# A change to a kernel

A Trainium2 kernel in raw Bass. Each change is traced through the code before it is run; then its result is given, and at the end why.

## The inputs

From the reference program:

~~~python
D_MODEL = 1024
BATCH = 1
SEQ = 256
DEPTH = 2
CTX_LEN = 256
GRID_W = 64
HEAD_DIM = 64
ROPE_THETA = 10000.0
EPS = 1e-6
NEG_INF = -1e30
D_FF = 2816
N_BRANCH = 4
BRANCH_W = 256
WA_Q_HEADS = 4
WA_KV_HEADS = 2
WA_WINDOW = 128
WA_BLOCK = 128
NA_HEADS = 4
NA_ROWS = 8
NA_COLS = 16
NA_QCOLS = 16
NA_KCOLS = 32
GA_Q_HEADS = 4
GA_KV_HEADS = 2
GA_BLOCK = 128
SSM_HEADS = 4
SSM_HEAD_DIM = 64
SSM_GROUPS = 2
SSM_STATE = 128
SSM_CONV = 5
SSM_CHUNK = 128
SSM_INNER = SSM_HEADS * SSM_HEAD_DIM
SSM_CONV_CH = SSM_INNER + 2 * SSM_GROUPS * SSM_STATE
IN_SIZES = (WA_Q_HEADS * HEAD_DIM, WA_KV_HEADS * HEAD_DIM, WA_KV_HEADS * HEAD_DIM,
            NA_HEADS * HEAD_DIM, NA_HEADS * HEAD_DIM, NA_HEADS * HEAD_DIM,
            GA_Q_HEADS * HEAD_DIM, GA_KV_HEADS * HEAD_DIM, GA_KV_HEADS * HEAD_DIM,
            SSM_INNER, SSM_CONV_CH, 2 * SSM_HEADS,
            N_BRANCH * D_MODEL)
kernel_name = 'hybrid_flow_backbone'
~~~

The reference program's inputs, by name, type and shape:

~~~text
x: float32 [1, 256, 1024]
c: float32 [1, 1024]
ctx: float32 [1, 256, 1024]
c_ctx: float32 [1024]
w_mod: float32 [2, 1024, 9216]
b_mod: float32 [2, 9216]
norm_ffn1: float32 [2, 1024]
ffn1_w_gate: float32 [2, 1024, 2816]
ffn1_w_up: float32 [2, 1024, 2816]
ffn1_w_down: float32 [2, 2816, 1024]
norm_mix: float32 [2, 1024]
w_in: float32 [2, 1024, 6920]
b_gate: float32 [2, 4096]
attn_sink: float32 [2, 4]
na_rpb: float32 [2, 4, 15, 31]
qk_norm_q: float32 [2, 64]
qk_norm_k: float32 [2, 64]
ssm_conv_w: float32 [2, 5, 768]
ssm_conv_b: float32 [2, 768]
ssm_dt_bias: float32 [2, 2, 4]
ssm_a_log: float32 [2, 2, 4]
ssm_d: float32 [2, 4]
ssm_norm: float32 [2, 256]
w_branch: float32 [2, 4, 256, 1024]
w_out: float32 [2, 1024, 1024]
norm_ffn2: float32 [2, 1024]
ffn2_w_gate: float32 [2, 1024, 2816]
ffn2_w_up: float32 [2, 1024, 2816]
ffn2_w_down: float32 [2, 2816, 1024]
final_norm: float32 [1024]
~~~

## The kernel

This version passes the check below. Parts that the changes do not touch are left out, as marked.

~~~python
# ... lines 1 to 4 stand in the diff
F32 = mybir.dt.float32
F32R = mybir.dt.float32r
ALU = mybir.AluOpType
ACT = mybir.ActivationFunctionType
AX_X = mybir.AxisListType.X
P = 128
LAYERS = 2
D = 1024
DC = D // P
LAT, CTX = 256, 256
TOK = LAT + CTX
# ... lines 16 to 20 left out
SCALE = HD ** -0.5
# ... lines 22 to 26 left out
MOD_CHUNKS = 9 * DC
AQ, AK, AV, BQ, BK, BV, CQ, CK, CV, Z, XS, SB_, SC_ = 0, 2, 3, 4, 6, 8, 10, 12, 13, 14, 16, 18, 20
# ... lines 29 to 93 left out
class Signal:
# ... lines 95 to 97 left out
    def done(self, ins, step=None):
        ins.then_inc(self.sem, self.by)
        self.count += self.by
        self.values[self.name, step] = self.count
    def mark(self, step):
        self.values[self.name, step] = self.count
    def wait(self, eng, step):
        eng.wait_ge(self.sem, self.values.get((self.name, step), self.by))
class Unit:
    def __init__(self, kind, rows, dmas):
        self.kind, self.rows, self.dmas = kind, rows, dmas
SLOTS = 4
SLOT_ROWS = 8
PARTS = [(0, 8), (8, 8), (16, 6)]
MOD_FIRST = 16
# ... lines 113 to 123 stand in the diff
        first[name] = len(units)
        units.extend(Unit(kind, rows, dmas) for _ in range(n))
    for l in range(LAYERS):
        if l == 0:
            stage("mod", MOD_FIRST, "mod", DC)
        for ffn in (1, 2):
            if ffn == 2:
                stage(("in", l), IN_CHUNKS, "product", DC)
                stage(("gates", l), EARLY, "product", DC)
                for d in range(DC):
                    if d + AHEAD < DC:
                        stage(("gate", l, d + AHEAD), 1, "product", DC)
                    stage(("branch", l, d), 1, "product", DC)
                stage(("out", l), DC, "product", DC)
# ... lines 138 to 145 stand in the diff
    for u, unit in enumerate(units):
        unit.slot = u % SLOTS
        count[unit.slot] += 16 * unit.dmas
        unit.loaded = count[unit.slot]
        unit.product = products
        products += unit.kind == "product"
    return units, first
def build(nc, values, x, c, ctx_tokens, c_ctx, w_mod, b_mod, norm_ffn1, ffn1_w_gate, ffn1_w_up, ffn1_w_down,
# ... lines 154 to 156 left out
    units, first = plan_units()
    product_units = [u for u, unit in enumerate(units) if unit.kind == "product"]
    ffn_weights = {1: (ffn1_w_gate, ffn1_w_up, ffn1_w_down), 2: (ffn2_w_gate, ffn2_w_up, ffn2_w_down)}
    with ExitStack() as ctx:
        def sb(name, shape, dt=F32, where=ctx):
            return where.enter_context(nc.sbuf_tensor(name, shape, dt))
        def signal(name, by=1):
            return Signal(nc, ctx, name, values, by)
        X = sb("X", [P, DC, TOK])
# ... lines 166 to 175 left out
        cact = sb("cact", [P, DC, 32])
        mod_row = sb("mod_row", [P, TOK])
        mod = sb("mod", [P, MOD_CHUNKS, 2])
# ... lines 179 to 182 left out
        spread_odd = sb("spread_odd", [P, 2, TOK])
        gstage = sb("gstage", [P, 2, TOK])
# ... lines 185 to 191 left out
        gatev = sb("gatev", [P, 3, DC, 2])
# ... lines 193 to 203 left out
        wdt_hi = sb("wdt_hi", [P, DC, 8], F32R)
        wdt_lo = sb("wdt_lo", [P, DC, 8], F32R)
# ... lines 206 to 211 stand in the diff
                K = sb("K", [P, 14, TOK], F32, mixer)
                v_tok = sb("v_tok", [P, 4, 4 * P], F32, mixer)
# ... lines 214 to 218 left out
        with ExitStack() as region:
# ... lines 220 to 225 left out
        cum_rows = nc.dram_tensor("cum_rows", (LAYERS, 8, TOK), F32, kind="Internal").ap()
        gate_rows = nc.dram_tensor("gate_rows", (LAYERS, STORED, P, TOK), F32, kind="Internal").ap()
        mod_rows = nc.dram_tensor("mod_rows", (LAYERS, 2, 4, MOD_CHUNKS * P), F32, kind="Internal").ap()
        bank = [ctx.enter_context(nc.psum_tensor(f"bank{b}", [P, TOK], F32)) for b in range(8)]
        def const(name):
            lo, hi = CONST_COLS[name]
            return cst[:, lo:hi]
        def chunk(c):
            return Q[:, QCHUNKS.index(c)] if c in QCHUNKS else K[:, KCHUNKS.index(c)]
        loaded = [ctx.enter_context(nc.semaphore(f"loaded{s}")) for s in range(SLOTS)]
        unit_done = ctx.enter_context(nc.semaphore("unit_done"))
# ... lines 237 to 242 left out
        inner_lo_made = ctx.enter_context(nc.semaphore("inner_lo_made"))
# ... lines 244 to 249 stand in the diff
        const_loads = signal("const_loads", 16)
# ... lines 251 to 259 left out
        vectors = signal("vectors")
# ... lines 261 to 294 left out
        merged = signal("merged")
# ... lines 296 to 301 left out
        y_made = signal("y_made")
# ... lines 303 to 327 left out
        def gates_at(last_layer, t):
            per = 2 if last_layer else 1
# ... lines 330 to 339 left out
        def gate_bank(idx, n):
            at = (idx % 2) * LAT if n == LAT else 0
# ... lines 342 to 375 left out
        TURN_AT = 5
        def next_norm(l, name):
# ... lines 378 to 381 left out
            if name == (2, 2):
                return ((l + 1, 1), TOK) if l + 1 < LAYERS else (("final", 0), LAT)
# ... lines 384 to 394 stand in the diff
                v = w[l].rearrange("(c p) n -> p c n", p=P)
                if rows is not None:
                    v = v[:, row0:row0 + rows, :]
                return v[:, :, bass.ds(col, P)]
            def load(u, i, per, *sources):
                unit = units[u]
                if u >= SLOTS or not isinstance(i, int):
                    old = units[u - SLOTS + per[0]]
                    if old.kind == "mod":
                        sp.wait_ge(unit_done, u - SLOTS + 1 + i * per[0])
                    else:
                        sp.wait_ge(lo_made, old.product - per[1] + 1 + i * per[1])
                for rows, src in sources:
                    sp.dma_start(raw[unit.slot][:, rows[0]:rows[1], :], src).then_inc(loaded[unit.slot], 16)
            def stage(u0, n, source):
                for j in range(SLOTS):
                    load(u0 + j, 0, (0, 0), *source(j))
                turns = (n - SLOTS) // SLOTS
# ... lines 413 to 420 left out
            for l in range(LAYERS):
                if l == 0:
                    stage(first["mod"], MOD_FIRST, lambda j: [((0, DC), columns(w_mod, 0, j * P))])
                for ffn in (1, 2):
                    wg, wu, wd = ffn_weights[ffn]
                    if ffn == 2:
                        for pos, col in enumerate(IN_ORDER):
                            load(first["in", l] + pos, 0, (0, 0), ((0, DC), columns(w_in, l, col * P)))
                        def gate_load(u, k, d):
                            load(u, 0, (0, 0), ((0, DC), columns(w_in, l, GATE_COL + k * D + d * P)))
                        for idx in range(EARLY):
                            gate_load(first["gates", l] + idx, idx // DC, idx % DC)
                        for d in range(DC):
                            if d + AHEAD < DC:
                                gate_load(first["gate", l, d + AHEAD], 3, d + AHEAD)
                            load(first["branch", l, d], 0, (0, 0),
                                 ((0, DC), w_branch[l].rearrange("k (c p) n -> p (k c) n", p=P)[:, :, d * P:(d + 1) * P]))
# ... lines 438 to 456 stand in the diff
                out_stored.done(sp.dma_start(out[0, t * P:(t + 1) * P, :], out_rows[:, t, :]), t)
            out_stored.wait(sp, 1)
        def split_hi(act, n, i=0, per=(0, 0)):
            if n >= len(product_units):
                return
            unit = units[product_units[n]]
            act.wait_ge(loaded[unit.slot], unit.loaded + i * (16 * unit.dmas * per[0] // SLOTS))
            if n >= 2:
                act.wait_ge(hi_used, n - 1 + i * per[1])
                act.wait_ge(lo_made, n - 1 + i * per[1])
            act.activation(w_hi[n % 2][:, 0:unit.rows, :], raw[unit.slot][:, 0:unit.rows, :], ACT.Copy).then_inc(hi_made, 1)
        def split_lo(dve, n, i=0, per=(0, 0)):
# ... lines 469 to 471 left out
            dve.wait_ge(hi_made, n + 1 + i * per[1])
            if n >= 2:
                dve.wait_ge(unit_done, product_units[n - 2] + 1 + i * per[0])
            dve.tensor_tensor(w_lo[n % 2][:, 0:unit.rows, :], raw[unit.slot][:, 0:unit.rows, :],
                              w_hi[n % 2][:, 0:unit.rows, :].bitcast(F32), ALU.subtract).then_inc(lo_made, 1)
        def turns(eng, n_turns, body):
            body(0)
            if n_turns > 2:
                with eng.Fori(1, n_turns - 1) as i:
# ... lines 481 to 499 stand in the diff
                unit = units[u]
                s = unit.product % 2
                pe.wait_ge(hi_made, unit.product + 1 + i * per[1])
                for psum, row0, rows, rhs, before in terms:
                    for k in range(rows):
                        if before:
                            before(k)
                        hi, lo = rhs(k)
                        pe.matmul(psum, w_hi[s][:, row0 + k, :], hi, start=(k == 0), stop=False)
                        mm = pe.matmul(psum, w_hi[s][:, row0 + k, :], lo, start=False, stop=False)
                mm.then_inc(hi_used, 1)
                pe.wait_ge(lo_made, unit.product + 1 + i * per[1])
                for psum, row0, rows, rhs, _ in terms:
                    for k in range(rows):
                        mm = pe.matmul(psum, w_lo[s][:, row0 + k, :], rhs(k)[0], start=False, stop=(k == rows - 1))
                mm.then_inc(unit_done, 1)
            def hi_pass(u, psum, n):
                unit = units[u]
                s = unit.product % 2
                pe.wait_ge(hi_made, unit.product + 1)
# ... lines 520 to 523 left out
            def lo_pass(u, psum, n):
                unit = units[u]
                s = unit.product % 2
                pe.wait_ge(lo_made, unit.product + 1)
                for k in range(DC):
                    mm = pe.matmul(psum, w_lo[s][:, k, :], h_hi[:, k, 0:n], start=False, stop=(k == DC - 1))
                mm.then_inc(unit_done, 1)
            def branch_product(l, d, n):
# ... lines 532 to 534 left out
                pe.wait_ge(hi_made, unit.product + 1)
                pe.wait_ge(lo_made, unit.product + 1)
                if d > 0 and d != 6:
                    merged.wait(pe, (l, d - 1 if d < 7 else 5))
                for k in range(4):
                    psum = branch_bank(d, k)[:, 0:n]
                    for c in range(2):
                        if d == 0:
                            y_made.wait(pe, (l, 2 * k + c))
                        row = w_hi[s][:, 2 * k + c, :]
# ... lines 545 to 552 left out
                mm.then_inc(unit_done, 1)
            def first_pair(a, b, n, key, between=None):
                for u, i, per in (a, b):
                    pe.wait_ge(lo_made, units[u].product + 1 + i * per[1])
                for step in range(DC + 2):
                    for which, ((u, _, _), k) in enumerate(((a, step), (b, step - 2))):
                        if not 0 <= k < DC:
                            continue
                        if which == 0:
                            h_made.wait(pe, (*key, k))
                        s = units[u].product % 2
                        psum, hi, lo = bank[which][:, 0:n], h_hi[:, k, 0:n], h_lo[:, k, 0:n]
                        pe.matmul(psum, w_hi[s][:, k, :], hi, start=(k == 0), stop=False)
                        mm = pe.matmul(psum, w_hi[s][:, k, :], lo, start=False, stop=False)
                        if k == DC - 1:
                            mm.then_inc(hi_used, 1)
                        mm = pe.matmul(psum, w_lo[s][:, k, :], hi, start=False, stop=(k == DC - 1))
                        if k == DC - 1:
                            mm.then_inc(unit_done, 1)
                            if which == 0 and between:
                                between()
            def h_rhs(n):
                return lambda k: (h_hi[:, k, 0:n], h_lo[:, k, 0:n])
# ... lines 576 to 581 left out
            def modulation(u, i, per, j, m):
                unit = units[u]
                pe.wait_ge(loaded[unit.slot], unit.loaded + i * (16 * per[0] // SLOTS))
                if j == 0 and m is not None:
                    pe.wait_ge(mod_copied, m)
                for k in range(DC):
                    rows = slice(32 * (k % 4), 32 * (k % 4) + 32)
                    mm = pe.matmul(bank[7][rows, j * P:(j + 1) * P], cact[:, k, :], raw[unit.slot][:, k, :],
                                   start=(k < 4), stop=(k >= 4))
                mm.then_inc(unit_done, 1)
            def turn_modulation(l, portion):
# ... lines 593 to 636 stand in the diff
                u0, a0 = first["down", l, ffn, part], add_first[l, (ffn, part)]
                rows = PARTS[part][1]
                last = inner_first[l, ffn, part] + rows
                for d in range(DC):
                    if a0 + d >= 2:
# ... lines 642 to 647 stand in the diff
                    n = in_tokens(l, NORMED[i])
                    if i > 0:
                        act_read.wait(pe, (l, "qk", i - 1))
                    squares.wait(pe, (l, "qk", i))
                    mm = pe.matmul(bank[5][:, 0:n], const("blockones"), wa[:, i % 2, 0:n], start=True, stop=True)
                elif step == "rope":
# ... lines 654 to 656 left out
                    if c in NORMED:
                        prepared.wait(pe, (l, "qk", NORMED.index(c)))
# ... lines 659 to 717 left out
            for l in range(LAYERS):
# ... lines 719 to 741 left out
                for pos, c in enumerate(IN_ORDER):
                    if pos >= 4:
                        projected.wait(pe, (l, IN_ORDER[pos - 4]))
                    if pos == 0:
                        const_loads.wait(pe, "all")
                        pe.wait_ge(inner_made, inner_first[l, 1, 2] + PARTS[2][1])
# ... lines 748 to 780 left out
                def mix(job):
                    br, i, st, _ = tasks[2 * job]
# ... lines 783 to 847 left out
                for d in range(DC):
                    pe.wait_ge(added, a0 + d - 1)
                    if d == 0:
                        merged.wait(pe, (l, 6))
                    product(u0 + d, 0, (0, 0), (bank[4 + d % 2][:, 0:n], 0, DC, h_rhs(n),
                                                (lambda k: h_made.wait(pe, (l, "merged", k))) if d == 0 else None))
# ... lines 854 to 866 left out
        def _(act):
# ... lines 868 to 871 left out
            def root(key, psum_signal, step, psum, dst, scale):
                psum_signal.wait(act, step)
# ... lines 874 to 880 stand in the diff
                        cols = slice(st * LAT, (st + 1) * LAT)
                        ins = act.activation(h_hi[:, k, cols], wa[:, k % 2, cols], ACT.Identity,
                                             bias=mod[:, 3 * mod_i * DC + k, st:st + 1])
                    h_hi_made.done(ins, (l, which, k))
# ... lines 885 to 902 stand in the diff
                        if j % 2 == 1:
                            act.wait_ge(inner_made, i * 2 + (c + 1))
                            act.activation(inner_hi[:, bass.ds(i * 2 + j // 2, 1), 0:n], wb[:, (j // 2) % 2:(j // 2) % 2 + 1, 0:n],
                                           ACT.Copy).then_inc(inner_hi_made, 1)
                turns(act, PARTS[part][1] // 2, body)
            def copy_modulation(done, m):
                act.wait_ge(unit_done, done)
                if not (isinstance(m, int) and m == 0):
                    act.wait_ge(mod_stored, m * 32)
                act.activation(mod_row[:, :], bank[7][:, :], ACT.Copy).then_inc(mod_copied, 1)
# ... lines 913 to 973 left out
            for l in range(LAYERS):
                last_layer = l == LAYERS - 1
                if l == 0:
                    for i in range(MOD_FIRST // 4):
                        copy_modulation(first["mod"] + 4 + i * 4, i)
                        if i == 1:
                            pe_start.wait(act, "packs")
# ... lines 981 to 1003 left out
                for pos, c in enumerate(IN_ORDER):
                    n = in_tokens(l, c)
                    split_hi(act, units[u0 + pos].product + 2)
                    act.wait_ge(unit_done, u0 + pos + 1)
# ... lines 1008 to 1023 left out
                def open_gate(idx, written, psum):
                    k, d = idx // DC, idx % DC
                    act.wait_ge(unit_done, written + 1)
# ... lines 1027 to 1030 left out
                    else:
# ... lines 1032 to 1035 left out
                        if d >= 4:
                            merged.wait(act, (l, d - 4))
# ... lines 1038 to 1078 left out
                def store_y(job):
                    br, i, st, _ = tasks[2 * job]
# ... lines 1081 to 1119 left out
                def split_merged(k):
                    merged.wait(act, (l, k))
                    if k == 0:
                        act.wait_ge(unit_done, first["gate", l, DC - 1] + 1)
# ... lines 1124 to 1139 left out
            for t in range(2):
                for half in range(2):
                    pe_start.wait(act, ("out", t, half))
                    ins = act.activation(out_rows[:, t, half * 512:(half + 1) * 512], bank[2 * t + half][:, :], ACT.Copy)
                    start_copied.done(ins, ("out", t))
        @block.vector
        def _(dve):
# ... lines 1147 to 1161 left out
            def norm_block(l, which, n, mod_i):
# ... lines 1163 to 1165 left out
                for k in range(DC + 1):
                    if k < DC:
# ... lines 1168 to 1170 left out
                        for st in streams(n):
                            cols = slice(st * LAT, (st + 1) * LAT)
                            ins = dve.scalar_tensor_tensor(out=wa[:, k % 2, cols], in0=X[:, k, cols], scalar=gain[:, mod_i, k, st:st + 1],
                                                           in1=rstd[:, cols], op0=ALU.mult, op1=ALU.mult)
                        normed.done(ins, (l, which, k))
                    if k >= 1:
# ... lines 1177 to 1179 left out
                        for st in streams(n):
                            cols = slice(st * LAT, (st + 1) * LAT)
                            ins = dve.scalar_tensor_tensor(out=h_lo[:, j, cols], in0=wa[:, j % 2, cols],
                                                           scalar=mod[:, 3 * mod_i * DC + j, st:st + 1],
                                                           in1=h_hi[:, j, cols].bitcast(F32), op0=ALU.add, op1=ALU.subtract)
                        h_made.done(ins, (l, which, j))
# ... lines 1186 to 1201 stand in the diff
                            dve.tensor_tensor(wb[:, b, 0:n], bank[j][:, 0:n], wa[:, b, 0:n], ALU.mult).then_inc(inner_made, 1)
                        if j % 2 == 1:
                            dve.wait_ge(inner_hi_made, i * 2 + (c + 1))
# ... lines 1205 to 1211 stand in the diff
                    split_lo(dve, units[u0 + d].product + 2)
                    if norm_key and d > 0:
                        add_square(norm_key, norm_n, d - 1)
                    for args in next_modulation(l, name, d):
                        modulation_vectors(*args)
                    dve.wait_ge(unit_done, u0 + d + 1)
                    for st in streams(n):
                        cols = slice(st * LAT, (st + 1) * LAT)
# ... lines 1220 to 1240 stand in the diff
                if step in ("v", "rope", "x", "tok", "cum", "tot", "cumtok"):
                    prep_done.wait(dve, (l, step, i))
                if step == "conv":
# ... lines 1244 to 1247 left out
                    acc = wb[:, i % 2, 0:nn].rearrange("p (s t) -> p s t", t=LAT)
                    for j in range(CONV):
                        src = padded[i % 2][:, 0:nn // LAT, j:j + LAT]
                        w = vec2[:, l, V_CONVW + 6 * j + i:V_CONVW + 6 * j + i + 1]
                        if j == 0:
                            ins = dve.tensor_scalar(acc, src, w, None, ALU.mult)
                        else:
                            ins = dve.scalar_tensor_tensor(out=acc, in0=src, scalar=w, in1=acc, op0=ALU.mult, op1=ALU.add)
# ... lines 1256 to 1293 left out
                elif step == "cumtok":
                    link(dve.tensor_scalar(nct[:, :, :], bank[4][:, 0:32].rearrange("p (t r) -> p t r", t=4), -1.0, None, ALU.mult))
                    for j in range(2):
                        ins = dve.tensor_tensor(tct[:, j, :], tot[:, :], nct[:, 2 + j, :], ALU.add)
                    prepared.done(ins, (l, "cumtok", 0))
            start_loads.wait(dve, "all")
            for l in range(LAYERS):
                for g in range(2):
                    for half in range(2):
                        rows = slice(half * HD, (half + 1) * HD)
                        head = 4 * l + 2 * g + half
                        ins = dve.tensor_copy(skip_w[rows, l, g:g + 1], skip_all[rows, head:head + 1])
            link(ins)
            for l in range(LAYERS):
# ... lines 1308 to 1324 left out
                for i in range(2):
                    ins = dve.memset(padded[i][:, :, 0:2], 0.0)
                    ins = dve.memset(padded[i][:, :, 2 + LAT:4 + LAT], 0.0)
# ... lines 1328 to 1337 left out
                def bound(t):
                    br, i, st, qt = tasks[t]
                    nk = TOK if st == 0 else CTX
                    for hh in range(2):
# ... lines 1342 to 1348 left out
                        if br == 0:
                            ins = dve.tensor_scalar(smax[:, s, 1:2], smax[:, s, 0:1], sink8[:, h:h + 1], -SCALE, ALU.max, ALU.mult)
                        else:
                            ins = dve.tensor_scalar(smax[:, s, 1:2], smax[:, s, 0:1], -SCALE, None, ALU.mult)
# ... lines 1353 to 1431 left out
                for d in range(DC):
# ... lines 1433 to 1436 left out
                    for k in range(4):
                        gate = (gate_slot(d, k) if k < 3 else last_gate(d))[:, 0:nq]
                        if k < 3:
                            branch_done.wait(dve, (l, d, k))
                        else:
                            dve.wait_ge(unit_done, first["branch", l, d] + 1)
# ... lines 1443 to 1445 left out
                    for k in range(1, 4):
                        merging.wait(dve, (l, d, k))
                        ins = dve.tensor_tensor(Q[:, d, 0:nq], Q[:, d, 0:nq], (gate_slot(d, k) if k < 3 else last_gate(d))[:, 0:nq], ALU.add)
# ... lines 1449 to 1462 left out
            for k in range(DC):
                normed.done(dve.scalar_tensor_tensor(out=X[:, k, 0:LAT], in0=X[:, k, 0:LAT], scalar=vec2[:, 0, V_FIN + k:V_FIN + k + 1],
                                                     in1=rstd[:, 0:LAT], op0=ALU.mult, op1=ALU.mult), ("final", k))
        @block.gpsimd
        def _(pool):
# ... lines 1468 to 1470 left out
            cleared.done(pool.memset(cact[:, :, :], 0.0), "all")
            def store_modulation(l, chunk0, m):
# ... lines 1473 to 1487 stand in the diff
                layer_loads.done(pool.dma_start(sink8[:, :], attn_sink[l:l + 1, :].to_broadcast([P, 4])))
                layer_loads.done(pool.dma_start(dtv[:, 0:1], ssm_dt_bias[l].rearrange("a (b o) -> (a b) o", o=1)))
                layer_loads.done(pool.dma_start(dtv[:, 1:2], ssm_a_log[l].rearrange("a (b o) -> (a b) o", o=1)))
                layer_loads.done(pool.dma_start(wdt_raw[:, :, :], w_in[l].rearrange("(c p) n -> p c n", p=P)[:, :, DT_COL:GATE_COL]), l)
            def neighbourhood_bias(l):
                const_loads.wait(pool, "all")
                if l == 0:
                    rows_written.wait(pool, "all")
                else:
                    merged.wait(pool, (l - 1, 7))
                for h in range(4):
                    for qr in range(ROWS):
                        t, a = qr // 2, qr % 2
                        src = bass.AP(bias_rows.tensor, bias_rows[l, h, ROWS - 1 - qr, 0, NA_COLS - 1:NA_COLS].offset,
                                      [[P - 1, GRID_W], [GRID_W * P, ROWS], [1, GRID_W]])
                        bias_loads.done(pool.dma_start(
                            nbias[a * GRID_W:(a + 1) * GRID_W, h, t, :].rearrange("p (r c) -> p r c", r=ROWS), src), l)
                bias_loads.wait(pool, l)
                tiles = [(h, t) for h in range(4) for t in range(2)]
                for h, t in tiles:
                    pool_chain.done(pool.tensor_tensor(nbias[:, h, t, :], nbias[:, h, t, :], const("nvalid"), ALU.mult), (l, h, t))
                for h, t in tiles:
                    pool_chain.wait(pool, (l, h, t))
                    bias_ready.done(pool.tensor_tensor(nbias[:, h, t, :], nbias[:, h, t, :], const("nneg"), ALU.add), l)
            def mixer_transfers(l):
                n = tokens(l, "q")
                tasks = attention_tasks(l == LAYERS - 1)
                for i in (1, 0):
                    prepared.wait(pool, (l, "rope", ROTATED.index(SWAPPED[i])))
# ... lines 1517 to 1522 left out
                def spread_rows(g):
                    for hh in range(2):
                        for r in range(2):
                            row = cum_rows[l, 4 * r + 2 * g + hh, 0:1]
# ... lines 1527 to 1536 left out
                for d in range(DC):
                    if d == 0:
                        bounded.wait(pool, (l, 2 * len(tasks) // 3 - 1, 1))
                    elif d == 1:
                        turned.wait(pool, (l, len(tasks) - 1, 1))
                    else:
                        merged.wait(pool, (l, d - 2))
                    for k in range(3):
                        gates_loaded[d % 2].done(pool.dma_start(gate_slot(d, k)[:, 0:n], gate_rows[l, k * DC + d, :, 0:n]), (l, d))
# ... lines 1546 to 1572 stand in the diff
        'norm_mix', 'w_in', 'b_gate', 'attn_sink', 'na_rpb', 'qk_norm_q', 'qk_norm_k', 'ssm_conv_w', 'ssm_conv_b',
        'ssm_dt_bias', 'ssm_a_log', 'ssm_d', 'ssm_norm', 'w_branch', 'w_out', 'norm_ffn2', 'ffn2_w_gate',
        'ffn2_w_up', 'ffn2_w_down', 'final_norm']
_OUTS = [((1, LAT, D), 'float32')]
def kernel(**inputs):
    import numpy as _np
    import concourse.bacc as _bacc
# ... lines 1580 to 1584 left out
    for _ in range(2):
        nc = _bacc.Bacc("TRN2", target_bir_lowering=False, num_devices=1)
        args = [nc.dram_tensor(n, a.shape, _mybir.dt.from_np(a.dtype), kind="ExternalInput").ap() for n, a in arrays.items()]
        for i, (shape, dtype) in enumerate(_OUTS):
            args.append(nc.dram_tensor(f"out_{i}_dram", shape, _mybir.dt.from_np(_np.dtype(dtype)), kind="ExternalOutput").ap())
# ... lines 1590 to 1592 left out
~~~

## The check

Each version is built for the chip and then run in the instruction-level simulator with its race detector on. The run must end, and the outputs must be finite and agree with the reference within bounds. A version can fail by a data race, a semaphore race, a deadlock, NaN or inf, wrong values, a read of memory that it has not written, or a refusal by the build. The simulator fills memory that was never written with NaN and refuses most reads of bytes that still belong to an earlier tile. The race detector takes semaphore waits and drains, with what follows from them, as order. Queue order serves between TensorE's matmuls and transposes, except in the row-tile case below; on another engine it does not order a compute instruction's write after an earlier compute instruction's read, whatever the distance. It also counts as data races, when nothing orders them, two engines on one PSUM bank and 32-partition quadrant, reads included; two matmuls from different row tiles of one tiling mode into one bank and quadrant; and two Pool instructions in which different Q7 cores both read or both write the same 16 partitions, the cores being counted from each operand's start partition. A wait on an engine's compute instruction covers its earlier compute instructions. Most reads of SBUF or PSUM bytes last written under another tensor's name are refused, padding included.

## Change 1, to the kernel above

~~~diff
--- before.py
+++ after.py
@@ -1,4 +1,5 @@
 from contextlib import ExitStack
+import math
 import numpy as np
 import concourse.bass as bass
 from concourse import mybir
@@ -113,11 +114,16 @@
 AHEAD = 3
 STORED = 3 * DC
 EARLY = STORED + AHEAD
-MOD_AT = {(0, 1, 0): (0, 16, 1), (0, 1, 1): (0, 32, 1), (0, 1, 2): (0, 48, 2),
-          (0, 2, 0): (1, 0, 1), (0, 2, 1): (1, 16, 1), (0, 2, 2): (1, 32, 1),
-          (1, 1, 0): (1, 44, 1), (1, 1, 2): (1, 60, 1)}
+GROUP = 4
+MAC_GROUPS = [(0, chunk) for chunk in range(MOD_FIRST, MOD_CHUNKS, GROUP)] + [(1, chunk) for chunk in range(0, MOD_CHUNKS, GROUP)]
+MAC_PHASES = {(0, 1): range(0, 14), (0, 2): range(14, 24), (1, 1): range(24, 32)}
+def group_streams(g):
+    l, chunk = MAC_GROUPS[g]
+    return range(1) if l == LAYERS - 1 and chunk >= 5 * DC else range(2)
 PORTIONS = {(0, "in"): (0, 2 * DC, (0,), ()), (0, "gate"): (2 * DC, 3 * DC, (), (0,)), (0, "rest"): (3 * DC, 9 * DC, (1, 2), (1, 2)),
-            (1, "in"): (0, 3 * DC, (0,), (0,)), (1, "rest"): (3 * DC, 9 * DC, (1, 2), (1, 2))}
+            (1, "in"): (0, 5 * DC, (0, 1), (0,)), (1, "rest"): (5 * DC, 9 * DC, (2,), (1, 2))}
+def portion_group(l, portion):
+    return [g for g, at in enumerate(MAC_GROUPS) if at[0] == l and at[1] < PORTIONS[l, portion][1]][-1]
 def plan_units():
     units, first = [], {}
     def stage(name, n, kind, rows, dmas=1):
@@ -138,8 +144,6 @@
             for part, (_, n) in enumerate(PARTS):
                 first["up", l, ffn, part] = len(units)
                 for _ in range(2 * n):
-                    if (l, ffn, part) in MOD_AT:
-                        units.extend(Unit("mod", DC, 1) for _ in range(MOD_AT[l, ffn, part][2]))
                     units.append(Unit("product", DC, 1))
                 stage(("down", l, ffn, part), DC, "product", n)
     count, products = [0] * SLOTS, 0
@@ -206,6 +210,7 @@
         with ExitStack() as region:
             inner_hi = sb("inner_hi", [P, 8, TOK], F32R, region)
             inner_lo = sb("inner_lo", [P, 8, TOK], F32R, region)
+            wm = [sb(f"wm{s}", [P, 2, TOK], F32, region) for s in range(3)]
         with ExitStack() as region:
             Q = sb("Q", [P, 8, TOK], F32, region)
             with ExitStack() as mixer:
@@ -244,6 +249,11 @@
         added = ctx.enter_context(nc.semaphore("added"))
         mod_copied = ctx.enter_context(nc.semaphore("mod_copied"))
         mod_stored = ctx.enter_context(nc.semaphore("mod_stored"))
+        wm_loaded = [signal(f"wm_loaded{s}", 16) for s in range(3)]
+        mac_dve = signal("mac_dve")
+        mac_pool = signal("mac_pool")
+        mac_scaled = signal("mac_scaled")
+        mac_summed = signal("mac_summed")
         mod_loads = signal("mod_loads", 16)
         mod_turned = signal("mod_turned")
         start_loads = signal("start_loads", 16)
@@ -384,11 +394,19 @@
             return None, 0
         n_roots = {next_norm(l, name)[0]: 3 * l + i for l in range(LAYERS) for i, name in enumerate([(1, 2), "out", (2, 2)])}
         def next_modulation(l, name, d):
-            if (l, name, d) == (0, (1, 0), 0):
-                return [(0, "gate")]
             if name == (1, 2) and d == TURN_AT:
                 return [(l, "rest")]
             return [(l + 1, "in")] if name == (2, 2) and d == TURN_AT and l + 1 < LAYERS else []
+        mac_acc = (gstage, spread_odd)
+        mac_after, sum_after, mac_slot = {}, {}, {}
+        for (l, ffn), groups in MAC_PHASES.items():
+            u0 = first["up", l, ffn, 0]
+            pace = (first["down", l, ffn, 2] + TURN_AT - 3 - u0) / len(groups)
+            for i, g in enumerate(groups):
+                for h in range(DC // 2):
+                    mac_slot[g, h] = (i * (DC // 2) + h) % 3
+                    mac_after.setdefault(u0 + int(pace * (i + h / (DC // 2))), []).append((g, h))
+                sum_after.setdefault(u0 + int(pace * (i + 1)) + 2, []).append(g)
         @block.sync
         def _(sp):
             def columns(w, l, col, rows=None, row0=0):
@@ -438,19 +456,12 @@
                         stage(first["out", l], DC, lambda j: [((0, DC), columns(w_out, l, j * P))])
                     for part, (c0, n) in enumerate(PARTS):
                         u0 = first["up", l, ffn, part]
-                        extra = MOD_AT.get((l, ffn, part))
-                        ahead = extra[2] if extra else 0
-                        step = 1 + ahead
                         def turn_loads(i, per):
                             for j in range(4):
-                                for q in range(ahead):
-                                    load(u0 + step * j + q, i, per, ((0, DC), columns(
-                                        w_mod, extra[0], i * (4 * ahead * P) + (extra[1] + ahead * j + q) * P)))
-                                load(u0 + step * j + step - 1, i, per,
-                                     ((0, DC), columns((wg, wu)[j % 2], l, i * (2 * P) + (c0 + j // 2) * P)))
+                                load(u0 + j, i, per, ((0, DC), columns((wg, wu)[j % 2], l, i * (2 * P) + (c0 + j // 2) * P)))
                         turn_loads(0, (0, 0))
                         with sp.Fori(1, n // 2) as i:
-                            turn_loads(i, (4 * step, 4))
+                            turn_loads(i, (4, 4))
                         stage(first["down", l, ffn, part], DC, lambda j: [((0, n), columns(wd, l, j * P, n, c0))])
             for t in range(2):
                 start_copied.wait(sp, ("out", t))
@@ -481,19 +492,8 @@
                     body(i)
             if n_turns > 1:
                 body(n_turns - 1)
-        def at(u0, j, i, step=1):
-            j = step * j + step - 1
-            return (u0 + 4 * step * i + j, 0, (0, 0)) if isinstance(i, int) else (u0 + j, i, (4 * step, 4))
-        def step_of(l, ffn, part):
-            return 1 + MOD_AT[l, ffn, part][2] if (l, ffn, part) in MOD_AT else 1
-        mod_first = {"start": 0}
-        n_mod = MOD_FIRST // 4
-        for key in sorted(MOD_AT):
-            mod_first[key] = n_mod
-            n_mod += PARTS[key[2]][1] // 2 * MOD_AT[key][2]
-        mod_first["end"] = n_mod
-        portion_fours = {(0, "in"): MOD_FIRST // 4, (0, "gate"): mod_first[0, 1, 1], (0, "rest"): mod_first[0, 2, 0],
-                         (1, "in"): mod_first[1, 1, 0], (1, "rest"): mod_first["end"]}
+        def at(u0, j, i):
+            return (u0 + 4 * i + j, 0, (0, 0)) if isinstance(i, int) else (u0 + j, i, (4, 4))
         @block.tensor
         def _(pe):
             def product(u, i, per, *terms):
@@ -593,44 +593,47 @@
                 mod_loads.wait(pe, (l, portion))
                 r0, r1, _, _ = PORTIONS[l, portion]
                 n = r1 - r0
-                pe.wait_ge(mod_copied, portion_fours[l, portion])
+                pe.wait_ge(mod_copied, MOD_FIRST // 4)
                 for s in range(2):
                     for j in range(4):
                         mm = pe.matmul(bank[7][:, s * MOD_CHUNKS + r0:s * MOD_CHUNKS + r1], scores_flat[0:n, (4 * s + j) * P:(4 * s + j + 1) * P],
                                        const("ident")[0:n, 0:n], start=(j == 0), stop=(j == 3))
                 mod_turned.done(mm, (l, portion))
+            def sum_macs(u):
+                for g in sum_after.get(u, ()):
+                    l, chunk0 = MAC_GROUPS[g]
+                    if g == 0:
+                        vectors.wait(pe, (0, "in"))
+                    elif l == 0 and chunk0 == 3 * DC:
+                        vectors.wait(pe, (0, "gate"))
+                    elif (l, chunk0) == (1, 5 * DC):
+                        vectors.wait(pe, (1, "in"))
+                    mac_dve.wait(pe, (g, DC - 1))
+                    if 1 in group_streams(g):
+                        mac_pool.wait(pe, (g, DC - 1))
+                    for s in group_streams(g):
+                        for q in range(GROUP):
+                            col = s * MOD_CHUNKS + chunk0 + q
+                            mm = pe.matmul(bank[7][:, col:col + 1], mac_acc[g % 2][:, s, q * P:(q + 1) * P], const("ones")[:, 0:1],
+                                           start=True, stop=True)
+                    mac_summed.done(mm, g)
             def up(l, ffn, part, n):
                 u0, c0 = first["up", l, ffn, part], inner_first[l, ffn, part]
-                step = step_of(l, ffn, part)
-                if (ffn, part) == (1, 0):
-                    vectors.wait(pe, (l, "in"))
-                if (l, ffn, part) == (0, 1, 1):
-                    vectors.wait(pe, (0, "gate"))
-                def body(i):
+                for i in range(PARTS[part][1] // 2):
                     start = 0
-                    if part == 0 and isinstance(i, int) and i == 0:
-                        m0 = mod_first.get((l, ffn, part))
-                        if step == 2:
-                            modulation(u0, 0, (0, 0), 0, m0)
+                    if part == 0 and i == 0:
                         for j in range(2):
                             pe.wait_ge(silu_done if j == 0 else inner_made, c0)
-                        first_pair(at(u0, 0, 0, step), at(u0, 1, 0, step), n, (l, ffn),
-                                   (lambda: modulation(u0 + 2, 0, (0, 0), 1, m0)) if step == 2 else None)
+                        first_pair(at(u0, 0, 0), at(u0, 1, 0), n, (l, ffn))
                         start = 2
                     for j in range(start, 4):
-                        u, ii, per = at(u0, j, i, step)
-                        for q in range(step - 1):
-                            index = (step - 1) * j + q
-                            modulation(u - (step - 1) + q, ii, per, index % 4, i * (step - 1) + (mod_first[l, ffn, part] + index // 4))
-                        if not (isinstance(i, int) and i == 0):
+                        if i > 0:
                             read = silu_done if j % 2 == 0 else inner_made
                             pe.wait_ge(read, i * 2 + (c0 + j // 2 - 1))
-                        product(*at(u0, j, i, step), (bank[j][:, 0:n], 0, DC, h_rhs(n), None))
-                turns(pe, PARTS[part][1] // 2, body)
+                        product(*at(u0, j, i), (bank[j][:, 0:n], 0, DC, h_rhs(n), None))
+                        sum_macs(u0 + 4 * i + j)
             def between(l, name, d):
                 key, n = next_norm(l, name)
-                for args in next_modulation(l, name, d):
-                    turn_modulation(*args)
                 if key and d == DC - 1:
                     sum_squares(key, n)
             def down(l, ffn, part, n):
@@ -642,6 +645,7 @@
                         pe.wait_ge(added, a0 + d - 1)
                     product(u0 + d, 0, (0, 0), (bank[4 + d % 2][:, 0:n], 0, rows, lambda k: (inner_hi[:, k, 0:n], inner_lo[:, k, 0:n]),
                                                 (lambda k: pe.wait_ge(inner_lo_made, last - rows + k + 1)) if d == 0 else None))
+                    sum_macs(u0 + d)
                     between(l, (ffn, part), d)
             def prepare(l, step, i):
                 if step == "qk":
@@ -874,7 +878,7 @@
                 roots.done(act.activation(dst, psum, ACT.Sqrt, bias=eps_col[0:psum.shape[0], 0:1], scale=scale), key)
             def norm_block(l, which, n, mod_i):
                 root((l, which), sums, (l, which), bank[6][:, 0:n], rstd[:, 0:n], 1.0 / D)
-                vectors.wait(act, (l, "in" if mod_i == 0 else "rest"))
+                vectors.wait(act, (l, "rest" if mod_i == 2 or (l, mod_i) == (0, 1) else "in"))
                 for k in range(DC):
                     normed.wait(act, (l, which, k))
                     for st in streams(n):
@@ -885,18 +889,14 @@
             def up(l, ffn, part, n):
                 u0, c0 = first["up", l, ffn, part], inner_first[l, ffn, part]
                 n0 = units[u0].product
-                step = step_of(l, ffn, part)
                 def body(i):
                     straight = isinstance(i, int)
                     for j in range(4):
-                        _, ii, per = at(u0, j, i, step)
+                        _, ii, per = at(u0, j, i)
                         c = c0 + j // 2
-                        if step > 1 and (step - 1) * (j + 1) % 4 == 0:
-                            copy_modulation(u0 + step * (j + 1) - 1 + i * (4 * step),
-                                            i * (step - 1) + (mod_first[l, ffn, part] + (step - 1) * (j + 1) // 4 - 1))
                         split_hi(act, n0 + j + 2 + (4 * i if straight else 0), ii, per)
                         if j % 2 == 0:
-                            act.wait_ge(unit_done, u0 + step * (j + 1) + i * (4 * step))
+                            act.wait_ge(unit_done, u0 + j + 1 + i * 4)
                             if not (straight and c + 2 * i < 2):
                                 act.wait_ge(inner_made, i * 2 + (c - 1))
                             act.activation(wa[:, (j // 2) % 2, 0:n], bank[j][:, 0:n], ACT.Silu).then_inc(silu_done, 1)
@@ -1186,16 +1186,15 @@
             def up(l, ffn, part, n):
                 u0, c0 = first["up", l, ffn, part], inner_first[l, ffn, part]
                 n0 = units[u0].product
-                step = step_of(l, ffn, part)
                 def body(i):
                     straight = isinstance(i, int)
                     for j in range(4):
-                        _, ii, per = at(u0, j, i, step)
+                        _, ii, per = at(u0, j, i)
                         c = c0 + j // 2
                         b = (j // 2) % 2
                         split_lo(dve, n0 + j + 2 + (4 * i if straight else 0), ii, per)
                         if j % 2 == 1:
-                            dve.wait_ge(unit_done, u0 + step * (j + 1) + i * (4 * step))
+                            dve.wait_ge(unit_done, u0 + j + 1 + i * 4)
                             dve.wait_ge(silu_done, i * 2 + (c + 1))
                             if not (straight and c + 2 * i < 2):
                                 dve.wait_ge(inner_lo_made, i * 2 + (c - 1))
@@ -1205,7 +1204,27 @@
                             at_chunk = bass.ds(i * 2 + j // 2, 1)
                             dve.tensor_tensor(inner_lo[:, at_chunk, 0:n], wb[:, b:b + 1, 0:n],
                                               inner_hi[:, at_chunk, 0:n].bitcast(F32), ALU.subtract).then_inc(inner_lo_made, 1)
-                turns(dve, PARTS[part][1] // 2, body)
+                        multiply_add(u0 + 4 * i + j)
+                for i in range(PARTS[part][1] // 2):
+                    if (l, ffn, part, i) == (0, 1, 0, 3):
+                        modulation_vectors(0, "gate")
+                    body(i)
+            def multiply_add(u):
+                for g, h in mac_after.get(u, ()):
+                    l, chunk0 = MAC_GROUPS[g]
+                    slot = mac_slot[g, h]
+                    acc = mac_acc[g % 2][:, 0, :]
+                    wm_loaded[slot].wait(dve, (g, h))
+                    if h == 0 and g >= 2:
+                        mac_summed.wait(dve, g - 2)
+                    for k in (2 * h, 2 * h + 1):
+                        row = wm[slot][:, k % 2, :]
+                        if k == 0:
+                            ins = dve.tensor_scalar(acc, row, cact[:, k, 0:1], None, ALU.mult)
+                        else:
+                            mac_dve.wait(dve, (g, k - 1))
+                            ins = dve.scalar_tensor_tensor(out=acc, in0=row, scalar=cact[:, k, 0:1], in1=acc, op0=ALU.mult, op1=ALU.add)
+                        mac_dve.done(ins, (g, k))
             def add_block(l, name, u0, n, gate_i):
                 norm_key, norm_n = next_norm(l, name)
                 for d in range(DC):
@@ -1220,21 +1239,27 @@
                         ins = dve.scalar_tensor_tensor(out=X[:, d, cols], in0=bank[4 + d % 2][:, cols], scalar=gatev[:, gate_i, d, st:st + 1],
                                                        in1=X[:, d, cols], op0=ALU.mult, op1=ALU.add)
                     ins.then_inc(added, 1)
+                    multiply_add(u0 + d)
             def modulation_vectors(l, portion):
-                mod_turned.wait(dve, (l, portion))
-                start_copied.wait(dve, "packs")
+                if (l, portion) == (0, "in"):
+                    mod_turned.wait(dve, (l, portion))
+                    start_copied.wait(dve, "packs")
+                else:
+                    mac_summed.wait(dve, portion_group(l, portion))
                 if (l, portion) == (1, "in"):
                     dve.wait_ge(added, add_first[l - 1, (1, 2)] + DC)
                 r0, r1, norms, gates = PORTIONS[l, portion]
-                for s in range(2):
+                halves = group_streams(portion_group(l, portion)) if portion != "in" else range(2)
+                for s in halves:
                     link(dve.tensor_tensor(mod[:, r0:r1, s], bank[7][:, s * MOD_CHUNKS + r0:s * MOD_CHUNKS + r1],
                                            vec1[:, l, V_BMOD + r0:V_BMOD + r1], ALU.add))
                 for i in norms:
-                    for s in range(2):
+                    for s in halves:
                         vectors.done(dve.scalar_tensor_tensor(out=gain[:, i, :, s], in0=mod[:, (3 * i + 1) * DC:(3 * i + 2) * DC, s], scalar=1.0,
                                                               in1=vec1[:, l, V_NORM + i * DC:V_NORM + (i + 1) * DC], op0=ALU.add, op1=ALU.mult), (l, portion))
                 for i in gates:
-                    vectors.done(dve.tensor_scalar(gatev[:, i, :, :], mod[:, (3 * i + 2) * DC:(3 * i + 3) * DC, :],
+                    n = len(halves)
+                    vectors.done(dve.tensor_scalar(gatev[:, i, :, 0:n], mod[:, (3 * i + 2) * DC:(3 * i + 3) * DC, 0:n],
                                                    0.5, None, ALU.mult), (l, portion))
                 vectors.wait(dve, (l, portion))
             def prepare(l, step, i):
@@ -1473,15 +1498,46 @@
                 pool.wait_ge(mod_copied, m + 1)
                 for s in range(2):
                     pool.dma_start(mod_rows[l, s, :, bass.ds(chunk0 * P, 4 * P)], mod_row[s::32, :]).then_inc(mod_stored, 16)
-            def load_modulation(l, portion):
-                pool.wait_ge(mod_stored, 32 * portion_fours[l, portion])
-                r0, r1, _, _ = PORTIONS[l, portion]
-                if portion != "in":
-                    mod_turned.wait(pool, (l, "gate" if (l, portion) == (0, "rest") else "in"))
-                elif l > 0:
-                    y_made.wait(pool, (l - 1, 7))
+            def load_modulation():
+                pool.wait_ge(mod_stored, 32 * (MOD_FIRST // 4))
+                r0, r1, _, _ = PORTIONS[0, "in"]
                 mod_loads.done(pool.dma_start(scores_flat[0:r1 - r0, :].rearrange("r (q c) -> r q c", c=P),
-                                              mod_rows[l].rearrange("s j (r c) -> r (s j) c", c=P)[r0:r1]), (l, portion))
+                                              mod_rows[0].rearrange("s j (r c) -> r (s j) c", c=P)[r0:r1]), (0, "in"))
+            def accumulate(l, ffn):
+                groups = MAC_PHASES[l, ffn]
+                pairs = [(g, h) for g in groups for h in range(DC // 2)]
+                if ffn == 2:
+                    merged.wait(pool, (l, 7))
+                def load(i):
+                    g, h = pairs[i]
+                    layer, chunk = MAC_GROUPS[g]
+                    wm_loaded[i % 3].done(pool.dma_start(
+                        wm[i % 3][:, :, :], w_mod[layer].rearrange("(k p) n -> p k n", p=P)[:, 2 * h:2 * h + 2, chunk * P:(chunk + GROUP) * P]), (g, h))
+                if groups[0] > 0:
+                    mac_dve.wait(pool, (groups[0] - 1, DC - 1))
+                    mac_pool.wait(pool, (groups[0] - 1, DC - 1))
+                for i in range(3):
+                    load(i)
+                for i, (g, h) in enumerate(pairs):
+                    if 1 in group_streams(g):
+                        wm_loaded[i % 3].wait(pool, (g, h))
+                        if h == 0 and g >= 2:
+                            mac_summed.wait(pool, g - 2)
+                        acc = mac_acc[g % 2][:, 1, :]
+                        for k in (2 * h, 2 * h + 1):
+                            row = wm[i % 3][:, k % 2, :]
+                            if k == 0:
+                                mac_pool.done(pool.tensor_scalar(acc, row, cact[:, k, 1:2], None, ALU.mult), (g, k))
+                                continue
+                            mac_pool.wait(pool, (g, k - 1))
+                            mac_scaled.done(pool.tensor_scalar(mod_row[:, :], row, cact[:, k, 1:2], None, ALU.mult), (g, k))
+                            mac_scaled.wait(pool, (g, k))
+                            mac_pool.done(pool.tensor_tensor(acc, acc, mod_row[:, :], ALU.add), (g, k))
+                    if i + 3 < len(pairs):
+                        if 1 in group_streams(g):
+                            mac_pool.wait(pool, (g, 2 * h + 1))
+                        mac_dve.wait(pool, (g, 2 * h + 1))
+                        load(i + 3)
             def small_loads(l):
                 if l > 0:
                     y_made.wait(pool, (l - 1, 7))
@@ -1546,27 +1602,18 @@
             small_loads(0)
             with pool.Fori(0, MOD_FIRST // 4) as i:
                 store_modulation(0, i * 4, i)
-            load_modulation(0, "in")
+            load_modulation()
             for l in range(LAYERS):
                 for h in range(4):
                     row = na_rpb[l, h, NA_ROWS - ROWS, 0:1]
                     src = bass.AP(row.tensor, row.offset, [[2 * NA_COLS - 1, 2 * ROWS - 1], [0, GRID_W], [1, P]])
                     rows_written.done(pool.dma_start(bias_rows[l, h], src), "all")
-            for key in sorted(MOD_AT):
-                l, chunk0, ahead = MOD_AT[key]
-                if key == (0, 1, 1):
-                    load_modulation(0, "gate")
-                if key == (0, 2, 0):
-                    load_modulation(0, "rest")
-                    neighbourhood_bias(0)
-                    mixer_transfers(0)
-                if key == (1, 1, 0):
-                    load_modulation(1, "in")
-                    small_loads(1)
-                m0 = mod_first[key]
-                with pool.Fori(0, PARTS[key[2]][1] // 2 * ahead) as i:
-                    store_modulation(l, i * 4 + chunk0, i + m0)
-            load_modulation(1, "rest")
+            accumulate(0, 1)
+            neighbourhood_bias(0)
+            mixer_transfers(0)
+            small_loads(1)
+            accumulate(0, 2)
+            accumulate(1, 1)
             neighbourhood_bias(1)
             mixer_transfers(1)
 _INS = ['x', 'c', 'ctx', 'c_ctx', 'w_mod', 'b_mod', 'norm_ffn1', 'ffn1_w_gate', 'ffn1_w_up', 'ffn1_w_down',
~~~

### Trace

1. Hunks in order.
- `import math` added.
- `MOD_AT` goes; `MAC_GROUPS` (14 groups of layer 0, 18 of layer 1), `MAC_PHASES` and new `PORTIONS` come.
- "mod" units leave the up stages.
- `wm0..2`, [P,2,TOK] each, join the inner region.
- Seven semaphores are added.
- `mac_after`, `sum_after` and `mac_slot` schedule the groups by unit.
- SP loads, `at` and the ACT/DVE `up` lose `step`.
- PE gains `sum_macs` (bank 7), and its `up` is unrolled.
- DVE gains `multiply_add`; `modulation_vectors` waits on `mac_summed`.
- Pool gains `accumulate`, using `mod_row`, `gstage` and `spread_odd`; `small_loads(1)` moves earlier.

2. Unit arithmetic. Phase (0,1) has up/down sizes 16, 8, 16, 8, 12, 8, so down part 2 starts at offset 60 and `pace = (60+5-3)/14` is about 4.43. Group 0 multiplies at offsets 0,1,2,3 and is summed at 4+2=6. Group 1 multiplies at 4,5,6,7 and is summed at 10. Group 13 multiplies from 57 to 60 and is summed at about 64, which is down d=4. Phases (0,2) and (1,1) have paces 6.2 and 7.75 and also end at d=4. PE calls `sum_macs` on every unit except offsets 0 and 1 of part 0, where no sum falls. DVE calls `multiply_add` for every `j` and every `d`, so no group is dropped.

3. Does PE wait on DVE work that waits on PE? At offset 6 PE needs `mac_dve (0,7)`, issued by DVE at offset 3, which needs `unit_done` only through unit 3. Group 2 starts at offset 8 and needs `mac_summed 0`, issued after unit 6; DVE has split two products ahead. In the middle, group 7 starts at offset 31 and needs group 5's sum at 28. Group 13's last quarter runs at d=0 and its sum at d=4; `modulation_vectors(0,"rest")` comes at d=5. The gate portion is called at turn 3, offset 12, and needs group 1's sum at 10. No cycle.

4. Is bank 7 read while PE writes it? Group 0 has `vectors.wait(pe, (0, "in"))`; group 2, chunk 24, waits on `(0, "gate")`; group 24, chunk 40, waits on `(1, "in")`. After group 13, PE must pass `h_made` of the mixer norm, which DVE issues after "rest". Group 14 follows `h_made` of ffn2, which covers earlier DVE reads and, through `h_hi_made`, ACT reads. The gates close every reader that is printed.

5. Do the sums give the right number? `mac_acc[...][:, s, q*P:(q+1)*P]` is a stationary 128x128 and `ones[:, 0:1]` the moving column, so the output is [128,1], the partition sum for each column of chunk `chunk0+q`. `start=True` clears bits over the bank, not data (the Trainium skill on PSUM), so earlier columns stay. Both operands are F32. `cact` columns 0 and 1 match the old rows `s::32`. The definition of `ones` is left out.

6. Portions. Layer 0 "gate" covers 16..24, groups 0 and 1; "rest" ends at group 13. Layer 1 "in" now covers 0..40, groups 14..23; "rest" covers 40..72, groups 24..31, stream 0 only. `norm_block` asks "rest" for mod_i 2 and for (0,1), otherwise "in"; layer 1's mixer norm thus finds both streams in "in". Gate 1 of layer 1 has only stream 0, enough if later tokens are LAT, as `(("final", 0), LAT)` suggests.

7. (1,"in") now also overwrites `gain[:,1]` and `mod[:,24:40]`, read by layer 0's mixer norm; its explicit `added` wait names ffn1, which is earlier than that norm. Is the write after a DVE read unordered? `normed` goes to ACT, whose `h_hi_made` DVE awaits; the h_lo reads give `h_made`, which PE awaits, and DVE then waits `mac_summed` of group 23. The chain closes it. Gates 1 and 2 are read before `added`, which PE awaits in `down`.

8. `wm` slots. In each phase the first three loads go out, then load i+3 follows `mac_dve.wait(pool, (g, 2*h+1))` and, with stream 1, `mac_pool`. At i=0 slot 0 gets load 3 only after k=0,1 were read. `mac_slot` restarts with the phase exactly as `i % 3` does. Each slot semaphore has one DMA in flight, since DVE awaited the preceding load. At phase change `groups[0]-1` is 13 or 23, both with two streams, so `mac_pool` has that key. For groups 24..31 Pool skips its reads and the DVE wait suffices.

9. Pool chain. `mod_row` is free after `mod_stored >= 128` (4 trips of 32). Each k first waits `mac_pool (g,k-1)`, which orders the new `mod_row` write after the old read; `mac_scaled` orders the add. At k=1 of a new group, `mac_pool (g,0)` covers the preceding group's add. All operands start at partition 0, so each core stays on its own partitions. `acc` at g>=2 waits `mac_summed g-2`. DVE has the same waits and touches half 0 only. `cact` is settled: Pool passed `mod_copied`, DVE passed `mod_turned`.

10. Address sharing. Inner tensors take 32 KiB, `wm` runs from 32 to 44 KiB; Q ends at 16 KiB, K at 44, `v_tok` at 52. So `wm` overlays K chunks 8..13. Phase (0,2) starts after `merged.wait(pool, (l, 7))`, which follows the DVE reads and, through `branch_done`, PE's. Before mixer 1 writes K, PE has awaited the last `mac_dve`, and the ACT writers await `unit_done`. The third region (left out) holds unseen tensors; Pool's first load comes after `mod_copied` 4, which passed `pe_start "packs"`. Whether anything there is read later above 32 KiB cannot be seen.

11. `gstage` and `spread_odd` in the mixer: ACT's `open_gate` waits `unit_done` after PE's sums; Pool's DMA into `spread_odd` presumably comes after `prepared`. In phase (0,2) DVE is behind `wm_loaded`, issued by a Pool that passed `merged (0,7)`. The lines that use these buffers are left out.

12. Loops. SP uses per (4,4): unit base u, wait `lo_made old.product-3+4i`, correct. ACT's Fori keeps 16 loads per slot per turn. DVE's `body(i)` with integers gives `inner_made` counts equal to the old first and last turns. `small_loads(1)` moved earlier still waits `y_made (0,7)` and follows gate loads that await `merged`.

13. Weighing: no fault is established. The riskiest new access is the `wm` DMA over K's bytes in phase (0,2), closed by `merged.wait(pool, (l, 7))`; the rest of the doubt lies in left-out users of the reused buffers and of the third region. The forecast is a pass.

Verdict before the run: it passes the check (chance of passing: 73 in 100).

### Result

The version passed the check. It also gave the right result on a Trainium2 chip.

## Why change 1 passed

A near version failed with a data race:

~~~text
RaceCondition: Single-core race (core 0)
WRITE(wm1) without proper synchronization with prior op READ(wm1) which is DVE instruction #1166, but this WRITE is only synchronized with DVE instructions through #1161. The current op is SDMA packets on SWDGE queue 0 (qPoolDynamic) engines 0,1,2,3,4,5,6,7,8,9,10,11,12,13,14,15 (#199 on engine 0).
[cut]
~~~

From that version to this one:

~~~diff
--- before.py
+++ after.py
@@ -1514,4 +1514,7 @@
                     wm_loaded[i % 3].done(pool.dma_start(
                         wm[i % 3][:, :, :], w_mod[layer].rearrange("(k p) n -> p k n", p=P)[:, 2 * h:2 * h + 2, chunk * P:(chunk + GROUP) * P]), (g, h))
+                if groups[0] > 0:
+                    mac_dve.wait(pool, (groups[0] - 1, DC - 1))
+                    mac_pool.wait(pool, (groups[0] - 1, DC - 1))
                 for i in range(3):
                     load(i)
~~~

The easiest break is where one `accumulate` call follows another. Inside a call, `load(i + 3)` comes after `mac_dve.wait(pool, (g, 2*h+1))`, but only while `i + 3 < len(pairs)`. The last three pairs therefore get no DVE wait.

Phase (0,2) has groups 14 to 23, so 40 pairs. Its last loop wait is at pair 36, on `(23, 1)`. Pairs 37, 38 and 39 use slots 1, 2 and 0. `accumulate(1, 1)` follows directly and refills all three; `merged.wait(pool, (l, 7))` stands only in the `ffn == 2` call. Pool's own multiplies of pair 39 show that its load arrived, not that DVE has read it.

The added `mac_dve.wait(pool, (groups[0] - 1, DC - 1))` waits, in `accumulate(1, 1)`, for `(23, 7)`, DVE's last multiply of phase (0,2), and a wait on an engine's compute instruction covers its earlier compute instructions.

The near version lacks this. Its message names a write of `wm1` by DMA on `qPoolDynamic`, a read by DVE instruction #1166, and order only through #1161. The phase and pair are not named: likely `accumulate(1, 1)` load 1 against pair 37, `(23, 1)` with k=2,3. The rule, from the check and the message, is that a DMA write into bytes that another engine's compute instructions read needs a wait reaching the last read. Pool's own `wm` reads are already ordered by `mac_scaled`.

The trace in hindsight. The forecast was right. Step 8 came to the deciding place, but checked only that the phase-change key exists ("so `mac_pool` has that key"). It did not say that the `mac_dve` half of that wait covers the three pairs left by the loop. Step 13 ranked phase (0,2) and `merged` as riskiest, whereas the near version's fault likely lies at (1,1), which has no `merged` wait.

Step 9 is false in "Each k first waits `mac_pool (g,k-1)`": k=0 issues without it and takes `continue`; only k=1 to 7 wait. The conclusion on `mod_row` stands, since k=0 does not write it.

Step 12 is false in "16 loads per slot per turn": a turn puts one load in each slot, and that load raises the slot's semaphore by 16. The wait values are right all the same.

Steps 5, 6, 10 and 11 leaned on left-out lines; step 11 says "presumably". The pass settles these doubts for this version's check.

To carry over. When a rotating load buffer is refilled by a second call of the same loop, count the last trips whose slots the loop did not wait for, and find the wait before the next call's first loads that covers every reader of them.
